# A change to a kernel

A Trainium2 kernel in raw Bass. Each change is traced through the code before it is run; then its result is given, and at the end why.

## The inputs

From the reference program:

~~~python
D_MODEL = 1024
BATCH = 1
SEQ = 128
DEPTH = 1
DEC_BATCH = 1
DEC_SEQ = 128
PAST_LEN = 128
GRID_W = 64
N_HEADS_ATT = 8
N_KV_HEADS = 2
GQA_GROUP = N_HEADS_ATT // N_KV_HEADS
DH_ATT = 64
D_ATT = N_HEADS_ATT * DH_ATT
ROPE_THETA = 10000.0
Q_BLOCK = 128
N_HEADS_M = 4
DH_M = 128
D_M = N_HEADS_M * DH_M
CHUNK = 128
D_MIX = D_ATT + D_M
N_GATE_COLS = 4 * N_HEADS_M
P_IN = D_ATT + 2 * N_KV_HEADS * DH_ATT + 4 * D_M + N_GATE_COLS
N_EXPERTS = 64
TOP_K = 8
N_GROUPS = 8
TOPK_GROUPS = 4
D_EXPERT = 256
ROUTED_SCALE = 2.5
TOKEN_BLOCK = 128
EPS = 1e-6
NEG_INIT = -1e30
kernel_name = "hybrid_mlstm_gqa_moe_diffusion_step"
_drawn_inputs = setup_inputs
def setup_inputs(seed: int = 0) -> dict:
    key = jax.random.key(seed)
    ks = jax.random.split(key, 32)
    nrm = lambda i, shape, s=1.0: jax.random.normal(ks[i], shape, jnp.float32) * s
    d = D_MODEL
    return {
        "x_prompt": nrm(0, (BATCH, SEQ, d)),
        "x_sample": nrm(1, (DEC_BATCH, DEC_SEQ, d)),
        "cache_attn_k": nrm(2, (DEC_BATCH, DEPTH, N_KV_HEADS, PAST_LEN, DH_ATT)),
        "cache_attn_v": nrm(3, (DEC_BATCH, DEPTH, N_KV_HEADS, PAST_LEN, DH_ATT)),
        "state_mlstm_c": nrm(4, (DEC_BATCH, DEPTH, 2, N_HEADS_M, DH_M, DH_M), 0.1),
        "state_mlstm_n": nrm(5, (DEC_BATCH, DEPTH, 2, N_HEADS_M, DH_M), 0.1),
        "state_mlstm_m": nrm(6, (DEC_BATCH, DEPTH, 2, N_HEADS_M), 0.5),
        "c": nrm(7, (DEC_BATCH, d)),
        "c_ctx": nrm(8, (d,)),
        "w_mod": nrm(9, (DEPTH, d, 6 * d), 0.3 * d ** -0.5),
        "b_mod": nrm(10, (DEPTH, 6 * d), 0.02),
        "norm1_w": 1.0 + nrm(11, (DEPTH, d), 0.05),
        "norm2_w": 1.0 + nrm(12, (DEPTH, d), 0.05),
        "w_in": nrm(13, (DEPTH, d, P_IN), d ** -0.5),
        "q_norm_w": 1.0 + nrm(14, (DEPTH, DH_ATT), 0.05),
        "k_norm_w": 1.0 + nrm(15, (DEPTH, DH_ATT), 0.05),
        "b_gates": nrm(16, (DEPTH, 2, 2, N_HEADS_M), 0.1) + jnp.array([0.0, 3.0], jnp.float32)[None, :, None, None],
        "m_norm_w": 1.0 + nrm(17, (DEPTH, D_M), 0.05),
        "w_out": nrm(18, (DEPTH, D_MIX, d), D_MIX ** -0.5),
        "router_w": nrm(19, (DEPTH, d, N_EXPERTS), d ** -0.5),
        "router_bias": nrm(20, (DEPTH, N_EXPERTS), 0.01),
        "w_gate": nrm(21, (DEPTH, N_EXPERTS, d, D_EXPERT), d ** -0.5),
        "w_up": nrm(22, (DEPTH, N_EXPERTS, d, D_EXPERT), d ** -0.5),
        "w_down": nrm(23, (DEPTH, N_EXPERTS, D_EXPERT, d), D_EXPERT ** -0.5),
        "ws_gate": nrm(24, (DEPTH, d, D_EXPERT), d ** -0.5),
        "ws_up": nrm(25, (DEPTH, d, D_EXPERT), d ** -0.5),
        "ws_down": nrm(26, (DEPTH, D_EXPERT, d), D_EXPERT ** -0.5),
    }
def setup_inputs(seed=0):
    import zlib
    import numpy as np
    out = dict(_drawn_inputs(seed))
    spreads = {}
    factors = {'cache_attn_k': 4.052,
     'cache_attn_v': 4.055,
     'state_mlstm_c': 5.06,
     'state_mlstm_n': 8.0,
     'state_mlstm_m': 7.33,
     'q_norm_w': 8.0,
     'm_norm_w': 8.0,
     'router_bias': 2.764}
    for name, (base, spread) in spreads.items():
        noise = np.random.default_rng([zlib.crc32(name.encode()), seed]).standard_normal(out[name].shape)
        drawn = base * np.exp(spread * noise) if base else spread * noise
        out[name] = __import__('jax').numpy.asarray(drawn.astype(out[name].dtype))
    for name, factor in factors.items():
        out[name] = (out[name] * factor).astype(out[name].dtype)
    return out
~~~

## The kernel

This version passes the check below. Parts that the changes do not touch are left out, as marked.

~~~python
from contextlib import ExitStack
import numpy as np
import concourse.bass as bass
from concourse import mybir
F32 = mybir.dt.float32
F32R = mybir.dt.float32r
I32 = mybir.dt.int32
ALU = mybir.AluOpType
ACT = mybir.ActivationFunctionType
AX = mybir.AxisListType
P = 128
NST = 2
D = 1024
KD = D // P
NH, NKV, DH = 8, 2, 64
GQ = NH // NKV
NM, DM = 4, 128
NE, TOPK, NG, TOPG = 64, 8, 8, 4
GE = NE // NG
FE = 256
# ... lines 21 to 28 left out
CHUNKS = [(0, 512), (512, 272), (784, 512), (1296, 512), (1808, 512), (2320, 512)]
HEADS = [[0, 2, 4, 6, 1, 3, 5, 7], [0, 2, 1, 3, 4, 6, 5, 7]]
ROWS = 40
CAP = 64
ROUNDS = NST * P // CAP
EW = KD * FE
# ... lines 35 to 41 stand in the diff
    ctx = ExitStack()
    with ctx:
        early = ExitStack()
        late = ExitStack()
        def sb(name, shape, dt=F32, where=ctx):
            return where.enter_context(nc.sbuf_tensor(name, shape, dt))
        def sem(name):
            return ctx.enter_context(nc.semaphore(name))
        def bc(ap, axis, shape):
            return ap.unsqueeze(axis).to_broadcast(shape)
        bank = [ctx.enter_context(nc.psum_tensor(f"bank{b}", [P, 512], F32)) for b in range(8)]
        filled = [sem(f"bank{b}_filled") for b in range(8)]
# ... lines 54 to 70 stand in the diff
            before[name] = n_drain[b]
            n_fill[b] += 1
            n_drain[b] += reads
            where[name], fills[name], drains[name] = b, n_fill[b], n_drain[b]
        def claim(name):
            if before[name]:
                nc.tensor.wait_ge(drained[where[name]], before[name])
            return bank[where[name]]
        def complete(name, ins):
            ins.then_inc(filled[where[name]], 1)
        def product(eng, name):
            eng.wait_ge(filled[where[name]], fills[name])
            return bank[where[name]]
        def drain(name, ins):
            ins.then_inc(drained[where[name]], 1)
        def evacuated(eng, name):
            eng.wait_ge(drained[where[name]], drains[name])
# ... lines 88 to 92 left out
        xt = sb("xt", [P, NST, D])
        over_hT = ExitStack()
        mixed_hi = sb("mixed_hi", [P, KD, NST * P], F32R, where=over_hT)
# ... lines 96 to 103 stand in the diff
        ones = sb("ones", [P, P])
        ccol = sb("ccol", [P, NST, KD])
# ... lines 106 to 113 stand in the diff
        acol2 = sb("acol2", [P, KD, NST])
        ss = sb("ss", [P, 2, NST])
        rstd = sb("rstd", [P, 2, NST])
        table_load = sb("table_load", [P, 1])
        xn = sb("xn", [P, KD * NST * P])
# ... lines 119 to 122 left out
        c0 = sb("c0", [P, 2 * NM, DM], where=early)
# ... lines 124 to 128 left out
        xnv = xn[:, :].rearrange("p (s k q) -> p s k q", s=NST, k=KD)
        pw = xn
        ptT = gb[:, :, :].rearrange("p a (h q) -> p a h q", h=NH)
        xlo = sb("xlo", [P, KD, NST * P], F32R, where=early)
# ... lines 133 to 143 left out
        m0 = sb("m0", [ROWS, 1], where=early)
        mlast = sb("mlast", [ROWS, 2], where=early)
        cols = sb("cols", [P, 4, ROWS], where=early)
# ... lines 147 to 149 left out
        xhi = sb("xhi", [P, KD, NST * P], F32R, where=over_dk)
# ... lines 151 to 162 left out
        ws = sb("ws", [P, SLOT], where=late)
        before_tok = sb("before_tok", [P, P], where=late)
        iota = sb("iota", [P, CAP], where=late)
        hhi = sb("hhi", [P, NST, KD, P], F32R, where=late)
        hlo = sb("hlo", [P, NST, KD, P], F32R, where=late)
# ... lines 168 to 199 left out
        x_loaded, c_loaded, col_loaded = sem("x_loaded"), sem("c_loaded"), sem("col_loaded")
        chunk_loaded = [sem(f"chunk_loaded{i}") for i in range(4)]
        chunk_used = sem("chunk_used")
# ... lines 203 to 212 stand in the diff
        qk_ms, qk_sd = sem("qk_ms"), sem("qk_sd")
# ... lines 214 to 241 left out
        def then_wait(eng, key, s, ins):
            seen[key] += 1
            ins.then_inc(s, 1)
            eng.wait_ge(s, seen[key])
# ... lines 246 to 252 stand in the diff
        mod_first = {}
# ... lines 254 to 265 stand in the diff
                last_use.append(f"pj{what}_1")
                if lo == 512:
                    loads.append([(w_in[:, :, 512:768], 0, 272), (w_in[:, :, 2816:2832], 256, 272)])
                else:
                    src = lo if lo < 512 else lo - 16
# ... lines 271 to 277 left out
        def proj_weights(c):
            w = CHUNKS[c][1]
# ... lines 280 to 286 stand in the diff
            base = (proj_chunk[c] % 4) * CH
            return w_rest_over[:, base:base + KD * w].rearrange("p (k n) -> p k n", k=KD)
# ... lines 289 to 294 stand in the diff
            eng.tensor_tensor(wout_lo[:, v, :], wout[:, v, :], wout_hi[:, v, :].bitcast(F32),
                              ALU.subtract).then_inc(wout_rest, 1)
        def expert_tiles(s):
            base = s * SLOT
# ... lines 299 to 306 left out
        def _(sp):
# ... lines 308 to 312 left out
            def load_chunk(i):
                if i >= 4:
                    chunk_free(i - 4)
                for src, off, w in loads[i]:
                    kk, n = src.shape[1], src.shape[2]
                    dst = chunk(i)[:, 0:kk * w].rearrange("p (k n) -> p k n", k=kk)[:, :, off:off + n]
# ... lines 319 to 328 stand in the diff
                load_chunk(i)
            def load_gate(s, e):
                sp.dma_start(ring[:, s * SLOT:s * SLOT + EW], gate_dram[e]).then_inc(g_loaded[s], 16)
# ... lines 332 to 338 left out
            load_gate(1, 1)
# ... lines 340 to 347 stand in the diff
# ... lines 348 to 390 left out
        def _(pool):
            def chain(ins):
                then_wait(pool, "pool", pool_done, ins)
            chain(pool.memset(ident[:, :], 0.0))
# ... lines 395 to 408 stand in the diff
# ... lines 409 to 411 left out
            pool.dma_start(bg[:, :, :, :].rearrange("p a b c -> p (a b c)"),
                           t["b_gates"][0].rearrange("a b c -> (a b c)").partition_broadcast(P)).then_inc(ml_loaded, 16)
            chain(pool.memset(m0[:, :], NEG))
# ... lines 415 to 424 stand in the diff
                               pattern=[[1, P]], channel_multiplier=-1).then_inc(const_masks, 1)
            pool.affine_select(out=mask[:, 1, :], in_=mask[:, 1, :], compare_op=ALU.is_ge, fill=NEG, base=0,
# ... lines 427 to 432 stand in the diff
# ... lines 433 to 467 left out
        def _(pe):
            mm = nc.tensor.matmul
# ... lines 470 to 506 stand in the diff
                for b in range(4):
                    ps = claim(f"{prefix}{b}")
                    for k in range(4):
# ... lines 510 to 536 stand in the diff
                    pe.wait_ge(qk_loaded, 16 * 6)
                ps = claim(f"aq{s}")
# ... lines 539 to 542 left out
                for g in range(NKV):
                    for n in range(s + 1):
                        src = kdup[:, n, g, :, :].rearrange("p a d -> p (a d)")
# ... lines 546 to 635 left out
            def m_out_transposes(s):
                pe.wait_ge(hm_ready, s + 1)
                ps = claim(f"hm{s}")
# ... lines 639 to 654 stand in the diff
            for q in range(2):
                ins = nc.tensor.transpose(ps[0:ROWS, q * P:q * P + P], gi[:, q, :], ident[:, :])
# ... lines 657 to 668 left out
            project(4)
            qk_transposes(1)
# ... lines 671 to 684 stand in the diff
# ... lines 685 to 687 left out
# ... lines 688 to 694 stand in the diff
            complete("nT", ins)
# ... lines 696 to 701 left out
            for s in range(NST):
                evacuated(pe, f"hm{s}")
                for n in range(2):
                    ps = claim(f"y{s}_{n}")
                    tok, w = slice(s * P, s * P + P), slice(512 * n, 512 * n + 512)
                    for k in range(KD):
                        if (s, n, k) == (0, 1, KD - 3):
                            m_out_transposes(1)
                        mm(ps[:, :], mixed_hi[:, k, tok], wout_hi[:, k, w], start=(k == 0), stop=False)
# ... lines 711 to 717 stand in the diff
# ... lines 718 to 879 left out
            with pe.If(cnt > overflow_at):
# ... lines 881 to 885 left out
                pe.sem_inc(all_done, 2)
# ... lines 887 to 895 stand in the diff
                for s in range(NST):
                    if i == 0:
# ... lines 898 to 904 stand in the diff
                for n in (1, 3):
                    ps = product(act, f"{prefix}{n}")
                    for i in range(4):
                        k = 4 * (n // 2) + i
                        ins = A(hT[:, k, P:2 * P], ps[:, i * P:i * P + P], ACT.Identity,
                                bias=b[:, 0, k, 1:2], scale=a[:, k, 1:2])
                    drain(f"{prefix}{n}", ins)
            def copy_out(name, dst, cols_=slice(0, 512), src_shape=None, **kw_):
                ps = product(act, name)
                src = ps[:, cols_]
# ... lines 915 to 937 stand in the diff
            def softmax_exp(s):
                nk = (s + 1) * P
                per = 512 // nk
                for h in range(NH):
# ... lines 942 to 947 left out
                    ins = A(pw[:, h * nk:(h + 1) * nk], bank[where[name]][:, (h % per) * nk:(h % per + 1) * nk], ACT.Exp,
                            bias=mx[:, s, h:h + 1], scale=DH ** -0.5, accum_out=rs[:, s, h:h + 1])
                    if h % per == per - 1:
                        drain(name, ins)
                act.wait_ge(drained[where[f"s{s}_{NH // per - 1}"]], drains[f"s{s}_{NH // per - 1}"])
# ... lines 953 to 962 stand in the diff
            proj_out(2)
            act.wait_ge(qk_ms, 2)
            A(rsq[:, :], ssq[:, :], ACT.Sqrt).then_inc(qk_sd, 1)
# ... lines 966 to 973 left out
            for d in range(2):
                r0 = 32 * d
                A(rows[r0:r0 + 8, 5, :], rows[r0:r0 + 8, 3, :], ACT.Exp, bias=mlast[r0:r0 + 8, 0:1])
# ... lines 977 to 995 stand in the diff
                    A(dec[:, d, :, :], dec[:, d, :, :], ACT.Exp).then_inc(dexp_ready, 1)
            def head_root(s):
                act.wait_ge(h_ms, s + 1)
                A(hss[:, 1, :], hss[:, 0, :], ACT.Sqrt).then_inc(h_sd, 1)
            def heads_transposed(s):
                ps = product(act, f"hm{s}")
                drain(f"hm{s}", A(mixed_hi[:, 4:8, s * P:s * P + P], ps[:, :].rearrange("p (a b) -> p a b", a=4), ACT.Copy))
# ... lines 1003 to 1009 stand in the diff
            copy_out("pv0", mixed_hi[:, 0:4, 0:P], slice(0, 512), (("p (a b) -> p a b",), dict(a=4)))
# ... lines 1011 to 1018 left out
            for s in range(NST):
                evacuated(act, f"pj5_{s}")
                A(og[:, s, :], og[:, s, :], ACT.Sigmoid).then_inc(o_sig, 1)
            decay_exp(1)
# ... lines 1023 to 1030 stand in the diff
                    ins = A(kw[:, d, h, :], ps[:, h * DM:h * DM + DM], ACT.Copy,
                            scale=cols[:, 3, 32 * d + NM + h:32 * d + NM + h + 1])
                drain(f"in_{d}", ins)
# ... lines 1034 to 1046 left out
            A(sc[:, :, :].rearrange("p s e -> p (s e)"), ps[:, 0:2 * NE], ACT.Sigmoid).then_inc(score_ready, 1)
            act.wait_ge(score_ready, 1)
            act.sem_inc(drained[where["rt"]], 1)
# ... lines 1050 to 1056 stand in the diff
                for q in range(4):
                    act.wait_ge(x_filled, group * 4 + (q + 1))
                    A(xe[:, 2 * q:2 * q + 2, :], bank[(7, 4, 5, 7)[q]][:, :].rearrange("p (a b) -> p a b", a=2),
                      ACT.Copy).then_inc(x_copied, 1)
# ... lines 1061 to 1087 left out
        def _(dve):
            V = nc.vector
            def chain(ins):
                then_wait(dve, "dve", dve_done, ins)
# ... lines 1092 to 1097 left out
            def token_norm(i):
                dve.wait_ge(sq_ready, 2 * (i + 1))
                V.tensor_scalar(ss[:, i, :], ss[:, i, :], 1.0 / D, EPS, ALU.mult, ALU.add).then_inc(ms_ready, 1)
# ... lines 1101 to 1115 stand in the diff
                                       in1=bc(ncol[:, i, :], 2, [P, KD, NST]), op0=ALU.add, op1=ALU.mult).then_inc(ready, 1)
                dve.wait_ge(ready, 1)
            def layer_input(prefix, a, b):
                for n in (0, 2):
                    ps = product(dve, f"{prefix}{n}")
                    for i in range(4):
                        k = 4 * (n // 2) + i
# ... lines 1123 to 1143 stand in the diff
                drain(f"pj{c}_0", V.tensor_copy(proj[:, 0, lo:lo + w], ps[:, 0:w]))
# ... lines 1145 to 1188 left out
                drain("gatesT", V.tensor_copy(rows[:, 2, :], ps[0:ROWS, P:2 * P]))
# ... lines 1190 to 1247 left out
            def heads_out(s):
# ... lines 1249 to 1286 left out
                V.tensor_scalar(hss[:, 0, :], hss[:, 0, :], 1.0 / DM, EPS, ALU.mult, ALU.add).then_inc(h_ms, 1)
                dve.wait_ge(h_sd, s + 1)
                chain(V.reciprocal(hss[:, 1, :], hss[:, 1, :]))
# ... lines 1290 to 1301 stand in the diff
            for q in range(2):
                for s in range(NST):
                    dst = gi[:, q, :].rearrange("p (d r) -> p d r", r=8)[:, 0::4, 4 * s:4 * s + 4]
# ... lines 1305 to 1311 stand in the diff
            double_keys(0)
            proj_out(2)
# ... lines 1314 to 1317 left out
            ps = product(dve, "ak0")
# ... lines 1319 to 1327 stand in the diff
            qk_norm(1)
# ... lines 1329 to 1331 left out
            proj_out(4)
# ... lines 1333 to 1345 stand in the diff
                for h in range(NM):
# ... lines 1347 to 1357 left out
            drain("km1", V.tensor_scalar(kmT[:, :, :].rearrange("p a b -> p (a b)"), ps[:, :], DM ** -0.5, None, ALU.mult))
            mixed_rest("pv0", 0)
            rest_of_wout(dve, 0)
            mixed_rest("pv1", 1)
            decay_logs(1)
# ... lines 1363 to 1369 stand in the diff
            dve.wait_ge(o_sig, 2)
            mixed_rest("hm0", 0)
# ... lines 1372 to 1412 left out
            V.sem_inc(chosen_ready, 1)
            for s in range(NST):
# ... lines 1415 to 1423 stand in the diff
# ... lines 1424 to 1510 left out
    tok = np.arange(P)
# ... lines 1512 to 1514 left out
    for axis, where in enumerate((tok // GRID_W, tok % GRID_W)):
# ... lines 1516 to 1535 left out
~~~

## The check

Each version is built for the chip and then run in the instruction-level simulator with its race detector on. The run must end, and the outputs must be finite and agree with the reference within bounds. A version can fail by a data race, a semaphore race, a deadlock, NaN or inf, wrong values, a read of memory that it has not written, or a refusal by the build. The simulator fills memory that was never written with NaN and refuses most reads of bytes that still belong to an earlier tile.

## Change 1, to the kernel above

~~~diff
--- before.py
+++ after.py
@@ -35,7 +35,10 @@
 SLOT = 3 * EW
 NSLOT = 4
 CT = 4
-BROW = P // CT * (CT - 1) + NST
+MR = P // CT * (CT - 1) + NST
+MW = D // CT
+MODS = ("A0", "A1", "g1", "m0", "m1", "g2")
+ORDER = [1, 0, 2, 3, 4, 5]
 SPANS = [(1, 4), (4, 8), (8, NE // 4 - 1)]
 CH = 4096
 def build(nc, t, o, overflow_at=CAP):
@@ -54,17 +57,18 @@
         drained = [sem(f"bank{b}_drained") for b in range(8)]
         def banks(text):
             return [(name, int(b), 1) for name, b in (item.split(":") for item in text.split())]
-        plan = banks("rA0_0:4 rA0_1:5 cA0:6 xT0:0 xT1:1 xT2:2 xT3:3 rA1_0:7 rA1_1:4 cA1:5 "
-                     "pj0_0:0 pj0_1:1 pj1_0:2 pj1_1:3 pj2_0:0 pj2_1:1 gatesT:5 pj3_0:2 pj3_1:3 aq0:6 ak0:7 "
-                     "s0_0:4 s0_1:5 rg1_0:6 rg1_1:7 cols:2 pj4_0:0 pj4_1:1 aq1:5 ak1:6 qm0:2 km0:3 rm0_0:7 rm0_1:4 "
-                     "s1_0:0 s1_1:1 s1_2:2 s1_3:3 cM0:5 pt0_0:4 pt0_1:6 st0:7 pj5_0:5 pj5_1:4 rm1_0:0 rm1_1:1 "
+        plan = banks("bT:6 xT0:0 xT1:1 xT2:2 xT3:3 rA0:4 cA0:5 rA1:6 cA1:7 "
+                     "pj1_0:4 pj1_1:5 pj0_0:2 pj0_1:3 pj2_0:0 pj2_1:1 gatesT:5 pj3_0:2 pj3_1:3 aq0:6 ak0:7 "
+                     "s0_0:4 s0_1:5 rg1:6 cols:2 pj4_0:0 pj4_1:1 aq1:5 ak1:6 qm0:2 km0:3 rm0:7 "
+                     "s1_0:0 s1_1:1 s1_2:2 s1_3:3 cM0:5 pt0_0:4 pt0_1:6 st0:7 pj5_0:5 pj5_1:4 rm1:0 "
                      "bm0_0:6 bm0_1:7 pv0:2 cM1:0 pt1_0:1 pt1_1:3 pt1_2:4 pt1_3:5 "
-                     "qm1:7 km1:0 pv1:1 nd0_0:2 nd0_1:3 den0:4 st1:5 bm1_0:6 bm1_1:7 c0:0 c1:1 rg2_0:6 rg2_1:7 in_0:2 in_1:3 "
+                     "qm1:7 km1:0 pv1:1 nd0_0:2 nd0_1:3 den0:4 st1:5 bm1_0:6 bm1_1:7 c0:0 c1:1 rg2:6 in_0:2 in_1:3 "
                      "gg1_0:4 gg1_1:5 gg1_2:6 gg1_3:7 nT:0 nd1_0:1 nd1_1:2 den1:3 hm0:4 y0_0:5 y0_1:6 hm1:7 "
                      "y1_0:0 y1_1:4 gg2_0:1 gg2_1:2 gg2_2:3 gg2_3:7 x2T0:5 x2T1:6 x2T2:0 x2T3:4 rt:5")
         plan += [("hb0_0", 6, 2), ("hb0_1", 4, 2), ("hb1_0", 0, 2), ("hb1_1", 1, 2), ("sg", 2, 1),
                  ("pos", 7, 1)]
-        plan = [(name, b, 2 if name in ("pv0", "pv1", "hm0", "hm1") else reads) for name, b, reads in plan]
+        plan = [(name, b, 2 if name in ("pv0", "pv1", "hm0", "hm1", "xT0", "xT1", "xT2", "xT3") else reads)
+                for name, b, reads in plan]
         where, fills, drains, before = {}, {}, {}, {}
         n_fill, n_drain = [0] * 8, [0] * 8
         for name, b, reads in plan:
@@ -96,8 +100,8 @@
         over_hT.close()
         hT = sb("hT", [P, KD, NST * P])
         gb = sb("gb", [P, NST, D])
-        rsb = sb("rsb", [BROW + 1, 2, D])
-        pick = sb("pick", [BROW + 1, NST, P])
+        rsb = sb("rsb", [MR, len(MODS), MW])
+        brow = sb("brow", [MR, 2, MW])
         rw = sb("rw", [P, KD, NE])
         rb = sb("rb", [P, NE])
         ident = sb("ident", [P, P])
@@ -106,8 +110,10 @@
         cexp = sb("cexp", [P, NST, KD])
         crec = sb("crec", [P, NST, KD])
         csil = sb("csil", [P, KD, P // CT])
-        bcol = sb("bcol", [P, 6, KD])
-        ncol = sb("ncol", [P, 2, KD])
+        bnr = sb("bnr", [8 * KD, P])
+        bnc = sb("bnc", [P, 8 * KD])
+        bcol = bnc[:, 0:6 * KD].rearrange("p (j k) -> p j k", j=6)
+        ncol = bnc[:, 6 * KD:8 * KD].rearrange("p (j k) -> p j k", j=2)
         modc = sb("modc", [P, 2, KD, NST])
         acol = sb("acol", [P, KD, NST])
         modc2 = sb("modc2", [P, 2, KD, NST])
@@ -203,10 +209,11 @@
         wout_loaded = sem("wout_loaded")
         qk_loaded, grow_loaded, ml_loaded, cm_loaded = sem("qk_loaded"), sem("grow_loaded"), sem("ml_loaded"), sem("cm_loaded")
         wsg_loaded, ws_loaded, rt_loaded = sem("wsg_loaded"), sem("ws_loaded"), sem("rt_loaded")
-        consts, const_masks, pick_ready = sem("consts"), sem("const_masks"), sem("pick_ready")
+        consts, const_masks, brow_clear = sem("consts"), sem("const_masks"), sem("brow_clear")
         late_consts = sem("late_consts")
         c_exp, c_silu = sem("c_exp"), sem("c_silu")
         x_upper, x_rest, w_upper, w_rest = sem("x_upper"), sem("x_rest"), sem("w_upper"), sem("w_rest")
+        pool_rest = sem("pool_rest")
         wout_upper, wout_rest = sem("wout_upper"), sem("wout_rest")
         sq_ready, ms_ready, sd_ready, xn_ready = sem("sq_ready"), sem("ms_ready"), sem("sd_ready"), sem("xn_ready")
         ab_ready, ab2_ready = sem("ab_ready"), sem("ab2_ready")
@@ -246,7 +253,7 @@
         def chunk(c, *dims):
             return ring[:, (c % 4) * CH:(c % 4 + 1) * CH]
         w_mod = t["w_mod"][0].rearrange("(p k) n -> p k n", k=KD)
-        w_in = t["w_in"][0].rearrange("(p k) n -> p k n", k=KD)
+        w_in = t["w_in"][0].rearrange("(k p) n -> p k n", k=KD)
         loads = []
         def mod_loads(q):
             return [[(w_mod[:, 4 * a:4 * a + 4, D * q:D * q + D], 0, D)] for a in range(2)]
@@ -254,12 +261,12 @@
         proj_chunk = {}
         last_use = []
         used = 0
-        for what in ("A0", "A1", 0, 1, 2, 3, "g1", 4, "m0", 5, "m1", "g2"):
+        for what in ("A0", "A1", 1, 0, 2, 3, "g1", 4, "m0", 5, "m1", "g2"):
             if isinstance(what, str):
                 mod_first[what] = len(loads)
-                loads += mod_loads(("A0", "A1", "g1", "m0", "m1", "g2").index(what))
+                loads += mod_loads(MODS.index(what))
                 used += 1
-                last_use += [used, f"r{what}_1"]
+                last_use += [used, f"r{what}"]
             else:
                 lo, w = CHUNKS[what]
                 proj_chunk[what] = len(loads)
@@ -280,7 +287,7 @@
             return chunk(proj_chunk[c])[:, 0:KD * w].rearrange("p (k n) -> p k n", k=KD)
         def proj_upper(c):
             w = CHUNKS[c][1]
-            base = (c % 2) * CH
+            base = (ORDER.index(c) % 2) * CH
             return w_upper_over[:, base:base + KD * w].rearrange("p (k n) -> p k n", k=KD)
         def proj_rest(c):
             w = CHUNKS[c][1]
@@ -289,6 +296,10 @@
         wout_hi = w_rest_over[:, 2 * CH:4 * CH].rearrange("p (k n) -> p k n", k=KD)
         wout_lo = w_upper_over[:, :].rearrange("p (k n) -> p k n", k=KD)
         assert {mod_first["g2"] % 4, mod_first["g2"] % 4 + 1} == {0, 1}
+        def rest_of_weights(eng, c):
+            eng.wait_ge(w_upper, ORDER.index(c) + 1)
+            eng.tensor_tensor(proj_rest(c), proj_weights(c), proj_upper(c).bitcast(F32),
+                              ALU.subtract).then_inc(pool_rest if c == 1 else w_rest, 1)
         def rest_of_wout(eng, half):
             eng.wait_ge(wout_upper, half + 1)
             v = slice(4 * half, 4 * half + 4)
@@ -319,10 +330,9 @@
                     sp.dma_start(dst, src).then_inc(chunk_loaded[i % 4], 16)
             sp.dma_start(ccol[:, 0, :], t["c_ctx"].rearrange("(p k) -> p k", k=KD)).then_inc(c_loaded, 16)
             sp.dma_start(ccol[:, 1, :], t["c"][0].rearrange("(p k) -> p k", k=KD)).then_inc(c_loaded, 16)
+            sp.dma_start(xt[:, 0, :], t["x_prompt"][0]).then_inc(x_loaded, 16)
+            sp.dma_start(xt[:, 1, :], t["x_sample"][0]).then_inc(x_loaded, 16)
             for i in range(N_LOADS):
-                if i == mod_first["A1"]:
-                    sp.dma_start(xt[:, 0, :], t["x_prompt"][0]).then_inc(x_loaded, 16)
-                    sp.dma_start(xt[:, 1, :], t["x_sample"][0]).then_inc(x_loaded, 16)
                 if i == mod_first["g2"]:
                     product(sp, "pj5_1")
                     sp.dma_start(wout, t["w_out"][0].rearrange("(k p) n -> p k n", p=P)).then_inc(wout_loaded, 16)
@@ -340,8 +350,10 @@
             load_up(0, 0)
             load_down(0, 0)
             product(sp, "den1")
-            sp.dma_start(ws[:, 0:EW], t["ws_gate"][0].rearrange("(p k) f -> p (k f)", k=KD)).then_inc(wsg_loaded, 16)
-            sp.dma_start(ws[:, EW:2 * EW], t["ws_up"][0].rearrange("(p k) f -> p (k f)", k=KD)).then_inc(ws_loaded, 16)
+            sp.dma_start(ws[:, 0:EW].rearrange("p (k f) -> p k f", k=KD),
+                         t["ws_gate"][0].rearrange("(k p) f -> p k f", k=KD)).then_inc(wsg_loaded, 16)
+            sp.dma_start(ws[:, EW:2 * EW].rearrange("p (k f) -> p k f", k=KD),
+                         t["ws_up"][0].rearrange("(k p) f -> p k f", k=KD)).then_inc(ws_loaded, 16)
             product(sp, "y1_1")
             sp.wait_ge(state_out, 16 * 6)
             sp.wait_ge(drained[where["y1_1"]], drains["y1_1"])
@@ -395,14 +407,7 @@
             pool.affine_select(out=ident[:, :], in_=ident[:, :], compare_op=ALU.not_equal, fill=1.0, base=0,
                                pattern=[[-1, P]], channel_multiplier=1).then_inc(consts, 1)
             pool.memset(ones[:, :], 1.0).then_inc(consts, 1)
-            chain(pool.memset(pick[:, :, :], 0.0))
-            for s in range(NST):
-                for r in [P // CT * c + s for c in range(CT)] + [BROW]:
-                    ins = pool.affine_select(out=pick[:, s, :], in_=pick[:, s, :], compare_op=ALU.not_equal, fill=1.0,
-                                             base=-r, pattern=[[0, P]], channel_multiplier=1)
-                    if r != BROW:
-                        chain(ins)
-                ins.then_inc(pick_ready, 1)
+            pool.memset(brow[:, :, :], 0.0).then_inc(brow_clear, 1)
             pool.dma_start(wqk[:, 0, :], t["q_norm_w"][0].partition_broadcast(P)).then_inc(qk_loaded, 16)
             pool.dma_start(wqk[:, 1, :], t["k_norm_w"][0].partition_broadcast(P)).then_inc(qk_loaded, 16)
             pool.dma_start(rope[:, :, :], t["rope"]).then_inc(qk_loaded, 16)
@@ -415,10 +420,14 @@
             for d in range(2):
                 pool.dma_start(m0[32 * d + NM:32 * d + 2 * NM, :],
                                t["state_mlstm_m"][0, 0, d].rearrange("(h a) -> h a", a=1)).then_inc(ml_loaded, 16)
+            pool.wait_ge(brow_clear, 1)
             for g in range(2):
-                pool.dma_start(rsb[BROW:BROW + 1, g, :],
-                               t["b_mod"][0:1, (3 * g + 2) * D:(3 * g + 3) * D]).then_inc(grow_loaded, 16)
-            pool.dma_start(rw[:, :, :], t["router_w"][0].rearrange("(p k) e -> p k e", k=KD)).then_inc(rt_loaded, 16)
+                for c in range(CT):
+                    r = P // CT * c
+                    lo = (3 * g + 2) * D + MW * c
+                    pool.dma_start(brow[r:r + NST, g, :],
+                                   t["b_mod"][0, lo:lo + MW].partition_broadcast(NST)).then_inc(grow_loaded, 16)
+            pool.dma_start(rw[:, :, :], t["router_w"][0].rearrange("(k p) e -> p k e", k=KD)).then_inc(rt_loaded, 16)
             pool.dma_start(rb[:, :], t["router_bias"][0].partition_broadcast(P)).then_inc(rt_loaded, 16)
             chain(pool.memset(mask[:, :, :], 0.0))
             pool.affine_select(out=mask[:, 0, :], in_=mask[:, 0, :], compare_op=ALU.is_ge, fill=NEG, base=0,
@@ -427,6 +436,7 @@
                                pattern=[[-1, P]], channel_multiplier=1).then_inc(const_masks, 1)
             pool.dma_start(n0r[:, :], t["state_mlstm_n"][0, 0].rearrange("a h d -> (a h) d")).then_inc(cm_loaded, 16)
             pool.dma_start(c0[:, :, :], t["state_mlstm_c"][0, 0].rearrange("a h d e -> d (a h) e")).then_inc(cm_loaded, 16)
+            rest_of_weights(pool, 1)
             pool.wait_ge(kout_ready, 1)
             pool.dma_start(o["new_attn_k"][0, 0].rearrange("h t d -> t h d"),
                            proj[:, 0, KA:VA].rearrange("p (h d) -> p h d", h=NKV)).then_inc(state_out, 16)
@@ -470,37 +480,37 @@
             def chunk_ready(i):
                 pe.wait_ge(chunk_loaded[i % 4], need[i])
             def mod_rows(name):
-                ps = [claim(f"r{name}_{n}") for n in range(2)]
+                ps = claim(f"r{name}")
                 for a in range(2):
                     i = mod_first[name] + a
                     chunk_ready(i)
                     w = chunk(i).rearrange("p (k n) -> p k n", k=CT)
-                    for n in range(2):
+                    for k in range(CT):
                         for c in range(CT):
                             r = P // CT * c
-                            ins = mm(ps[n][r:r + P // CT, :], csil[:, 4 * a + c, :], w[:, c, 512 * n:512 * n + 512],
-                                     start=(a == 0), stop=(a == 1))
-                        if a == 1:
-                            complete(f"r{name}_{n}", ins)
+                            ins = mm(ps[r:r + P // CT, 0:MW], csil[:, CT * a + k, :], w[:, k, MW * c:MW * c + MW],
+                                     start=(a == 0 and k == 0), stop=(a == 1 and k == CT - 1))
                     if a == 0:
                         ins.then_inc(chunk_used, 1)
-            def mod_columns(name, buf):
-                evacuated(pe, f"r{name}_0")
-                evacuated(pe, f"r{name}_1")
+                complete(f"r{name}", ins)
+            def mod_columns(name):
+                evacuated(pe, f"r{name}")
                 prod = f"c{name}" if name[0] == "A" else f"cM{name[1]}"
                 ps = claim(prod)
-                for k in range(KD):
-                    ins = mm(ps[:, NST * k:NST * k + NST], rsb[0:BROW, buf, k::KD], pick[0:BROW, :, 0],
-                             start=True, stop=True)
+                for j in range(MW // P):
+                    ins = nc.tensor.transpose(ps[:, P * j:P * j + MR], rsb[:, MODS.index(name), P * j:P * j + P],
+                                              ident[0:MR, 0:MR])
                 complete(prod, ins)
-            def mod_spread(name, buf):
-                evacuated(pe, f"r{name}_0")
-                evacuated(pe, f"r{name}_1")
-                pe.wait_ge(grow_loaded, 32)
+            def mod_spread(name):
+                evacuated(pe, f"r{name}")
                 for s in range(NST):
                     for n in range(2):
                         ps = claim(f"g{name}_{2 * s + n}")
-                        ins = mm(ps[:, :], pick[:, s, :], rsb[:, buf, 512 * n:512 * n + 512], start=True, stop=True)
+                        for c in (2 * n, 2 * n + 1):
+                            r = P // CT * c + s
+                            ins = mm(ps[:, MW * (c - 2 * n):MW * (c - 2 * n + 1)],
+                                     ident[0:MR, r:r + 1].to_broadcast([MR, P]), rsb[:, MODS.index(name), :],
+                                     start=True, stop=True)
                         complete(f"g{name}_{2 * s + n}", ins)
             def transpose_tokens(prefix, ready, count):
                 pe.wait_ge(ready, count)
@@ -510,27 +520,35 @@
                         ins = nc.tensor.transpose(ps[:, k * P:k * P + P], xnv[:, b % 2, 4 * (b // 2) + k, :], ident[:, :])
                     complete(f"{prefix}{b}", ins)
             def project(c):
-                lo, w = CHUNKS[c]
-                chunk_ready(proj_chunk[c])
-                if c:
-                    pe.wait_ge(x_upper, 1)
-                    pe.wait_ge(x_rest, 1)
-                    pe.wait_ge(w_upper, c)
-                    pe.wait_ge(w_rest, c)
-                wv = proj_weights(c)
-                for s in range(NST):
-                    ps = claim(f"pj{c}_{s}")
+                w = CHUNKS[c][1]
+                pe.wait_ge(w_upper, ORDER.index(c) + 1)
+                ps = [claim(f"pj{c}_{s}") for s in range(NST)]
+                def with_upper(s):
                     tok = slice(s * P, s * P + P)
                     for k in range(KD):
-                        if c == 0:
-                            if k % 4 == 0:
-                                evacuated(pe, f"xT{s + k // 2}")
-                            ins = mm(ps[:, 0:w], hT[:, k, tok], wv[:, k, :], start=(k == 0), stop=(k == KD - 1))
-                            continue
-                        mm(ps[:, 0:w], xhi[:, k, tok], proj_upper(c)[:, k, :], start=(k == 0), stop=False)
-                        mm(ps[:, 0:w], xhi[:, k, tok], proj_rest(c)[:, k, :], start=False, stop=False)
-                        ins = mm(ps[:, 0:w], xlo[:, k, tok], proj_upper(c)[:, k, :], start=False, stop=(k == KD - 1))
+                        mm(ps[s][:, 0:w], xhi[:, k, tok], proj_upper(c)[:, k, :], start=(k == 0), stop=False)
+                    if c == 1:
+                        pe.wait_ge(x_rest, s + 1)
+                    for k in range(KD):
+                        mm(ps[s][:, 0:w], xlo[:, k, tok], proj_upper(c)[:, k, :], start=False, stop=False)
+                def with_rest(s):
+                    for k in range(KD):
+                        ins = mm(ps[s][:, 0:w], xhi[:, k, s * P:s * P + P], proj_rest(c)[:, k, :], start=False,
+                                 stop=(k == KD - 1))
                     complete(f"pj{c}_{s}", ins)
+                if c == 1:
+                    for s in range(NST):
+                        pe.wait_ge(x_upper, s + 1)
+                        with_upper(s)
+                    pe.wait_ge(pool_rest, 1)
+                    for s in range(NST):
+                        with_rest(s)
+                    return
+                with_upper(0)
+                pe.wait_ge(w_rest, ORDER.index(c))
+                with_rest(0)
+                with_upper(1)
+                with_rest(1)
             def qk_transposes(s):
                 pe.wait_ge(qk_ready, s + 1)
                 if s == 1:
@@ -639,16 +657,18 @@
                 for h in range(NM):
                     ins = nc.tensor.transpose(ps[:, h * P:h * P + P], hs[:, s, h * DM:h * DM + DM], ident[:, :])
                 complete(f"hm{s}", ins)
+            pe.wait_ge(consts, 2)
+            pe.wait_ge(col_loaded, 48)
+            ps = claim("bT")
+            complete("bT", nc.tensor.transpose(ps[:, 0:8 * KD], bnr[:, :], ident[0:8 * KD, 0:8 * KD]))
             pe.wait_ge(c_silu, 1)
-            pe.wait_ge(pick_ready, 2)
+            transpose_tokens("xT", xn_ready, 2)
             mod_rows("A0")
-            mod_columns("A0", 0)
-            pe.wait_ge(consts, 2)
-            transpose_tokens("xT", xn_ready, 2)
+            mod_columns("A0")
             mod_rows("A1")
-            mod_columns("A1", 1)
+            mod_columns("A1")
+            project(1)
             project(0)
-            project(1)
             project(2)
             pe.wait_ge(gates_in, 1)
             ps = claim("gatesT")
@@ -671,14 +691,14 @@
             m_transposes(0)
             mod_rows("m0")
             scores(1)
-            mod_columns("m0", 1)
+            mod_columns("m0")
             weight_transposes(0)
             m_scores(0)
             project(5)
             mod_rows("m1")
             m_max_rows(0)
             attend(0)
-            mod_columns("m1", 1)
+            mod_columns("m1")
             weight_transposes(1)
             m_transposes(1)
             attend(1)
@@ -688,7 +708,7 @@
             m_state()
             mod_rows("g2")
             m_initial()
-            mod_spread("g1", 0)
+            mod_spread("g1")
             evacuated(pe, "den0")
             ps = claim("nT")
             ins = nc.tensor.transpose(ps[0:NH, 0:P], dens[:, 1, :], ident[:, :])
@@ -711,7 +731,7 @@
                         mm(ps[:, :], mixed_hi[:, k, tok], wout_lo[:, k, w], start=False, stop=False)
                         ins = mm(ps[:, :], xlo[:, k, tok], wout_hi[:, k, w], start=False, stop=(k == KD - 1))
                     complete(f"y{s}_{n}", ins)
-            mod_spread("g2", 1)
+            mod_spread("g2")
             transpose_tokens("x2T", xn_ready, 4)
             pe.wait_ge(rt_loaded, 32)
             ps = claim("rt")
@@ -887,9 +907,9 @@
         @block.scalar
         def _(act):
             A = nc.scalar.activation
-            act.dma_start(bcol[:, :, :], t["b_mod"][0].rearrange("(j p k) -> p j k", j=6, k=KD)).then_inc(col_loaded, 16)
-            act.dma_start(ncol[:, 0, :], t["norm1_w"][0].rearrange("(p k) -> p k", k=KD)).then_inc(col_loaded, 16)
-            act.dma_start(ncol[:, 1, :], t["norm2_w"][0].rearrange("(p k) -> p k", k=KD)).then_inc(col_loaded, 16)
+            act.dma_start(bnr[0:6 * KD, :], t["b_mod"][0].rearrange("(r q) -> r q", q=P)).then_inc(col_loaded, 16)
+            act.dma_start(bnr[6 * KD:7 * KD, :], t["norm1_w"][0].rearrange("(r q) -> r q", q=P)).then_inc(col_loaded, 16)
+            act.dma_start(bnr[7 * KD:8 * KD, :], t["norm2_w"][0].rearrange("(r q) -> r q", q=P)).then_inc(col_loaded, 16)
             act.wait_ge(c_loaded, 32)
             A(cexp[:, :, :], ccol[:, :, :], ACT.Exp, scale=-1.0).then_inc(c_exp, 1)
             def token_norm(i):
@@ -898,7 +918,7 @@
                         act.wait_ge(x_loaded, 32)
                     else:
                         act.wait_ge(x1_ready, 2 * (s + 1))
-                    A(xnv[:, s, :, :], xt[:, s, :], ACT.Square, accum_out=ss[:, i, s:s + 1]).then_inc(sq_ready, 1)
+                    A(xn[:, s * D:s * D + D], xt[:, s, :], ACT.Square, accum_out=ss[:, i, s:s + 1]).then_inc(sq_ready, 1)
                 act.wait_ge(ms_ready, i + 1)
                 A(rstd[:, i, :], ss[:, i, :], ACT.Sqrt).then_inc(sd_ready, 1)
             def layer_input(prefix, a, b):
@@ -915,23 +935,29 @@
                 if src_shape:
                     src = src.rearrange(*src_shape[0], **src_shape[1])
                 drain(name, A(dst, src, ACT.Copy, **kw_))
-            def rows_out(name, buf):
-                ps = product(act, f"r{name}_1")
-                drain(f"r{name}_1", A(rsb[0:BROW, buf, 512:1024], ps[0:BROW, :], ACT.Copy))
-            rows_out("A0", 0)
-            token_norm(0)
-            rows_out("A1", 1)
-            act.wait_ge(ab_ready, 1)
-            layer_input("xT", acol, modc)
-            for b in (0, 2):
-                evacuated(act, f"xT{b}")
-            act.wait_ge(drained[where["xT3"]], drains["xT3"])
-            A(xhi[:, :, :], hT[:, :, :], ACT.Copy).then_inc(x_upper, 1)
+            def rows_out(name):
+                ps = product(act, f"r{name}")
+                drain(f"r{name}", A(rsb[:, MODS.index(name), :], ps[0:MR, 0:MW], ACT.Copy))
             def upper_weights(c):
                 act.wait_ge(chunk_loaded[proj_chunk[c] % 4], need[proj_chunk[c]])
-                if c > 2:
-                    product(act, f"pj{c - 2}_1")
+                if ORDER.index(c) >= 2:
+                    product(act, f"pj{ORDER[ORDER.index(c) - 2]}_1")
                 A(proj_upper(c), proj_weights(c), ACT.Copy).then_inc(w_upper, 1)
+            token_norm(0)
+            rows_out("A0")
+            upper_weights(1)
+            act.wait_ge(ab_ready, 1)
+            for s in range(NST):
+                for b in (s, s + 2):
+                    ps = product(act, f"xT{b}")
+                    for i in range(4):
+                        k = 4 * (b // 2) + i
+                        ins = A(xhi[:, k, s * P:s * P + P], ps[:, i * P:i * P + P], ACT.Identity,
+                                bias=modc[:, 0, k, s:s + 1], scale=acol[:, k, s:s + 1])
+                ins.then_inc(x_upper, 1)
+                act.wait_ge(x_upper, s + 1)
+                for b in (s, s + 2):
+                    act.sem_inc(drained[where[f"xT{b}"]], 1)
             def proj_out(c):
                 lo, w = CHUNKS[c]
                 copy_out(f"pj{c}_1", proj[:, 1, lo:lo + w], slice(0, w))
@@ -953,10 +979,10 @@
                 act.sem_inc(p_exp, 1)
             def evacuated_pt0():
                 act.wait_ge(filled[where["pt0_1"]], fills["pt0_1"])
-            upper_weights(1)
+            upper_weights(0)
+            proj_out(1)
             upper_weights(2)
             proj_out(0)
-            proj_out(1)
             upper_weights(3)
             act.wait_ge(qk_ms, 1)
             A(rsq[:, :], ssq[:, :], ACT.Sqrt).then_inc(qk_sd, 1)
@@ -977,19 +1003,17 @@
             A(rows[:, 6, :], rows[:, 6, :], ACT.Exp, scale=-1.0)
             A(rows[:, 7, :], rows[:, 4, :], ACT.Exp, bias=m0[:, :]).then_inc(rows_exp, 1)
             softmax_exp(0)
-            rows_out("g1", 0)
             upper_weights(5)
             proj_out(4)
             copy_out("aq1", qT[:, :, :].rearrange("p a b -> p (a b)"))
             copy_out("qm0", qmT[:, :, :].rearrange("p a b -> p (a b)"))
-            rows_out("m0", 1)
+            rows_out("m0")
             for b in range(2):
                 copy_out(f"pt0_{b}", ptT[:, 0, 4 * b:4 * b + 4, :].rearrange("p a b -> p (a b)"))
             softmax_exp(1)
             copy_out("st0", stS[:, :, :].rearrange("p a b -> p (a b)"))
             proj_out(5)
-            product(act, "cM0")
-            rows_out("m1", 1)
+            rows_out("m1")
             def decay_exp(s):
                 for d in range(2):
                     act.wait_ge(dlog_ready, 2 * s + d + 1)
@@ -1003,7 +1027,7 @@
             def upper_wout(half):
                 if half == 0:
                     act.wait_ge(wout_loaded, 16)
-                    product(act, "rm1_1")
+                    product(act, "rm1")
                 v = slice(4 * half, 4 * half + 4)
                 A(wout_hi[:, v, :], wout[:, v, :], ACT.Copy).then_inc(wout_upper, 1)
             decay_exp(0)
@@ -1023,8 +1047,6 @@
             head_root(0)
             for d in range(2):
                 copy_out(f"c{d}", cst[:, NM * d:NM * d + NM, :].rearrange("p a b -> p (a b)"))
-            product(act, "cM1")
-            rows_out("g2", 1)
             for d in range(2):
                 ps = product(act, f"in_{d}")
                 for h in range(NM):
@@ -1050,7 +1072,7 @@
             for s in range(NST):
                 for a in range(2):
                     ps = product(act, f"hb{s}_{a}")
-                    drain(f"hb{s}_{a}", A(hhi[:, s, 4 * a:4 * a + 4, :], ps[:, :].rearrange("p (a b) -> p a b", a=4), ACT.Copy))
+                    drain(f"hb{s}_{a}", A(hhi[:, s, :, 64 * a:64 * a + 64], ps[:, :].rearrange("p (q k) -> p k q", k=KD), ACT.Copy))
             ps = product(act, "sg")
             drain("sg", A(ssil[:, :, :], ps[:, :].rearrange("p (a b) -> p a b", a=JF), ACT.Silu))
             def gathered(group):
@@ -1101,15 +1123,17 @@
                 dve.wait_ge(sd_ready, i + 1)
                 chain(V.reciprocal(rstd[:, i, :], rstd[:, i, :]))
                 for s in range(NST):
-                    V.tensor_scalar(xnv[:, s, :, :], xt[:, s, :].rearrange("t (p k) -> t k p", k=KD),
+                    V.tensor_scalar(xn[:, s * D:s * D + D], xt[:, s, :],
                                     rstd[:, i, s:s + 1], None, ALU.mult).then_inc(xn_ready, 1)
-            def rows_out(name, buf):
-                ps = product(dve, f"r{name}_0")
-                drain(f"r{name}_0", V.tensor_copy(rsb[0:BROW, buf, 0:512], ps[0:BROW, :]))
+            def gate_rows_out(name):
+                ps = product(dve, f"r{name}")
+                drain(f"r{name}", V.tensor_tensor(rsb[:, MODS.index(name), :], ps[0:MR, 0:MW], brow[:, name == "g2", :], ALU.add))
             def mod_vector(name, q, j, mc):
                 ps = product(dve, name)
-                drain(name, V.tensor_tensor(mc[:, q, :, :], ps[:, 0:KD * NST].rearrange("p (k s) -> p k s", k=KD),
-                                            bc(bcol[:, j, :], 2, [P, KD, NST]), ALU.add))
+                out = mc[:, q, :, :].rearrange("p (c j) s -> p c j s", j=MW // P)
+                src = ps[:, 0:MW].rearrange("p (j c r) -> p c j r", j=MW // P, c=CT)[:, :, :, 0:NST]
+                bias = bcol[:, j, :].rearrange("p (c j) -> p c j", j=MW // P)
+                drain(name, V.tensor_tensor(out, src, bc(bias, 3, [P, CT, MW // P, NST]), ALU.add))
             def mod_scale(name, i, mc, ac, ready):
                 evacuated(dve, name)
                 V.scalar_tensor_tensor(out=ac[:, :, :], in0=mc[:, 1, :, :], scalar=1.0,
@@ -1123,21 +1147,29 @@
                         ins = V.tensor_scalar(hT[:, k, 0:P], ps[:, i * P:i * P + P],
                                               a[:, k, 0:1], b[:, 0, k, 0:1], ALU.mult, ALU.add)
                     drain(f"{prefix}{n}", ins)
-            rows_out("A0", 0)
-            dve.wait_ge(col_loaded, 48)
+            ps = product(dve, "bT")
+            drain("bT", V.tensor_copy(bnc[:, :], ps[:, 0:8 * KD]))
+            token_norm(0)
+            evacuated(dve, "bT")
             mod_vector("cA0", 0, 0, modc)
-            token_norm(0)
-            rows_out("A1", 1)
+            ps = product(dve, "rA1")
+            drain("rA1", V.tensor_copy(rsb[:, 1, :], ps[0:MR, 0:MW]))
             mod_vector("cA1", 1, 1, modc)
             evacuated(dve, "cA0")
             mod_scale("cA1", 0, modc, acol, ab_ready)
-            layer_input("xT", acol, modc)
-            dve.wait_ge(x_upper, 1)
-            V.tensor_tensor(xlo[:, :, :], hT[:, :, :], xhi[:, :, :].bitcast(F32), ALU.subtract).then_inc(x_rest, 1)
-            def rest_of_weights(c):
-                dve.wait_ge(w_upper, c)
-                V.tensor_tensor(proj_rest(c), proj_weights(c), proj_upper(c).bitcast(F32),
-                                ALU.subtract).then_inc(w_rest, 1)
+            for s in range(NST):
+                for b in (s, s + 2):
+                    ps = product(dve, f"xT{b}")
+                    for i in range(4):
+                        k = 4 * (b // 2) + i
+                        ins = V.tensor_scalar(hT[:, k, s * P:s * P + P], ps[:, i * P:i * P + P],
+                                              acol[:, k, s:s + 1], modc[:, 0, k, s:s + 1], ALU.mult, ALU.add)
+                    drain(f"xT{b}", ins)
+                for b in (s, s + 2):
+                    evacuated(dve, f"xT{b}")
+                dve.wait_ge(x_upper, s + 1)
+                V.tensor_tensor(xlo[:, :, s * P:s * P + P], hT[:, :, s * P:s * P + P],
+                                xhi[:, :, s * P:s * P + P].bitcast(F32), ALU.subtract).then_inc(x_rest, 1)
             def proj_out(c):
                 lo, w = CHUNKS[c]
                 ps = product(dve, f"pj{c}_0")
@@ -1290,12 +1322,11 @@
                 chain(V.tensor_tensor(out, out, bc(hss[:, 1, :], 2, [P, NM, DM]), ALU.mult))
                 chain(V.tensor_tensor(hs[:, s, :], hs[:, s, :], mw[:, :], ALU.mult))
                 V.tensor_tensor(hs[:, s, :], hs[:, s, :], og[:, s, :], ALU.mult).then_inc(hm_ready, 1)
-            rest_of_weights(1)
-            rest_of_weights(2)
-            proj_out(0)
+            rest_of_weights(dve, 0)
             V.memset(rows[:, :, :], 0.0)
             chain(V.memset(gi[:, :, :], 0.0))
             proj_out(1)
+            rest_of_weights(dve, 2)
             dve.wait_ge(ml_loaded, 48)
             evacuated(dve, "pj1_0")
             evacuated(dve, "pj1_1")
@@ -1305,7 +1336,8 @@
                     src = proj[:, s, GT:QM].rearrange("p (q d h) -> p q d h", q=2, d=2)[:, q]
                     ins = V.tensor_tensor(dst, src, bg[:, q, :, :], ALU.add)
             ins.then_inc(gates_in, 1)
-            rest_of_weights(3)
+            proj_out(0)
+            rest_of_weights(dve, 3)
             qk_mean_square(0)
             qk_norm(0)
             V.sem_inc(kout_ready, 1)
@@ -1319,9 +1351,10 @@
             for g in range(NKV):
                 ins = V.tensor_copy(kT[:, g, 0, :], ps[:, 2 * g * P:2 * g * P + P])
             drain("ak0", ins)
-            rest_of_weights(4)
+            rest_of_weights(dve, 4)
             softmax_max(0)
-            rows_out("g1", 0)
+            dve.wait_ge(grow_loaded, 128)
+            gate_rows_out("g1")
             ps = product(dve, "cols")
             V.tensor_copy(cols[:, :, :].rearrange("p a b -> p (a b)"), ps[:, 0:4 * ROWS])
             drain("cols", V.tensor_copy(n0c[:, :], ps[:, 4 * ROWS:4 * ROWS + NH]))
@@ -1333,13 +1366,11 @@
             copy_out("ak1", kT[:, :, :, :].rearrange("p a b c -> p (a b c)"))
             ps = product(dve, "km0")
             drain("km0", V.tensor_scalar(kmT[:, :, :].rearrange("p a b -> p (a b)"), ps[:, :], DM ** -0.5, None, ALU.mult))
-            rest_of_weights(5)
-            rows_out("m0", 1)
+            rest_of_weights(dve, 5)
             softmax_max(1)
             mod_vector("cM0", 0, 3, modc2)
             softmax_norm(1)
             proj_out(5)
-            rows_out("m1", 1)
             product(dve, "pj5_1")
             evacuated(dve, "cols")
             for d in range(2):
@@ -1363,7 +1394,7 @@
             dve.wait_ge(mw_loaded, 16)
             dve.wait_ge(o_sig, 1)
             heads_out(0)
-            rows_out("g2", 1)
+            gate_rows_out("g2")
             decay_scores(1)
             ps = product(dve, "nT")
             drain("nT", V.tensor_copy(nst[:, :], ps[0:NH, 0:P]))
@@ -1415,9 +1446,9 @@
                 for a in range(2):
                     ps = product(dve, f"hb{s}_{a}")
                     dve.wait_ge(drained[where[f"hb{s}_{a}"]], drains[f"hb{s}_{a}"] - 1)
-                    v = slice(4 * a, 4 * a + 4)
-                    ins = V.tensor_tensor(hlo[:, s, v, :], ps[:, :].rearrange("p (a b) -> p a b", a=4),
-                                          hhi[:, s, v, :].bitcast(F32), ALU.subtract)
+                    v = slice(64 * a, 64 * a + 64)
+                    ins = V.tensor_tensor(hlo[:, s, :, v], ps[:, :].rearrange("p (q k) -> p k q", k=KD),
+                                          hhi[:, s, :, v].bitcast(F32), ALU.subtract)
                     drain(f"hb{s}_{a}", ins)
             evacuated(dve, "hb1_1")
             V.sem_inc(hhi_ready, 1)
~~~

### Trace

1. Hunks in order.
- Constants: `MR`=98, `MW`=256, `MODS`, `ORDER`=[1,0,2,3,4,5].
- Plan: one bank per `r*`, new `bT:6`, and `xT0..3` with two reads each.
- SBUF: `rsb` [98,6,256]; new `brow`, `bnr`, `bnc`; `pick` goes.
- Semaphores: `brow_clear` and `pool_rest`.
- Layout: `w_in`, router and shared weights read as `(k p)`.
- Load order and `proj_upper` slots follow `ORDER`; x loads first.
- Pool: clears `brow`, runs eight bias DMAs and takes the rest of chunk 1.
- PE: `mod_rows`, `mod_columns`, `mod_spread`, `project` and the start order.
- ACT and DVE: both read every `xT` bank. Rows, biases and `hb` copies are reshaped.

2. Space, per partition. Old: `rsb` 8192 + `pick` 1024 + columns 256 = 9472 bytes. New: 6144 + `brow` 2048 + `bnr` 512 + `bnc` 256 = 8960. The total shrinks.

3. Does one bank hold four accumulation groups safely in `mod_rows`? Rows r = 0, 32, 64, 96 are four quadrants. `start=(a == 0 and k == 0)` fires once per quadrant, and the last matmul has a=1, k=3. The Trainium skill's PSUM page says a first matmul clears bits per bank and written quadrant, so the groups are independent. 32 rows each fill 0..127, so `ps[0:MR, 0:MW]` is written.

4. Do the columns land right? For j=1, c=3, s=1, the transpose puts row 97 at column 128+97=225. `"p (j c r) -> p c j r"` reads 128+96+1=225. The feature is 768+128+p, so k=7=2·3+1, as `(c j)` gives. `bnr` row 8j+k holds features 128k+q of part j, and the transposed `bnc` agrees. `evacuated(dve, "bT")` precedes the first `mod_vector`.

5. Gate rows. `pool.wait_ge(brow_clear, 1)` orders the memset before the DMAs. 2·4 DMAs give 128, matching `dve.wait_ge(grow_loaded, 128)`. In `mod_spread`, n=1 takes c=2,3 at columns 0 and 256. The second start clears bits only and nothing accumulates there. The index `name == "g2"` is 0 or 1, an ordinary Python integer value.

6. Feature layout. `xn` is now natural, so the transpose gives feature 128k+p, matching `(k p)` in `w_in`, router and shared weights. Experts need 8q+k: for a=1, `"p (q k) -> p k q"` puts 512+8u+k at q=64+u, in slice 64..127, and the DVE half uses the same slice. `w_mod` and `csil` keep `(p k)`.

7. Weight buffers. Loads: A0 0,1; A1 2,3; pj1 4; pj0 5; pj2 6; pj3 7; g1 8,9; pj4 10; m0 11,12; pj5 13; m1 14,15; g2 16,17. 16%4=0 satisfies the assertion. Upper slots for 1,0,2,3 are 0,1,0,1. `upper_weights(2)` waits for `pj1_1`, and `upper_weights(3)` for `pj0_1`. Rest slot 2 passes from pj2 to pj4: `w_upper` reaching 5 needs `pj2_1`, which closes the overwrite.

8. Counts. `w_rest` reaches 1..5 for chunks 0,2,3,4,5, and `project` waits `ORDER.index(c)`, which is 1..5. Chunk 1 uses `pool_rest`, with one writer. `x_upper` and `x_rest` reach 2, and `project(1)` waits 1 and then 2 on each.

9. Can the start deadlock? PE takes `bT` once `consts`=2 and `col_loaded`=48. DVE copies it, then both engines run `token_norm(0)`. PE fills xT0..3 and rA0. ACT drains rA0, PE makes cA0, then rA1 after `bT` is drained. DVE drains rA1, then cA0 and cA1, and raises `ab_ready`. ACT's `upper_weights(1)` needs chunk 0 freed, which PE's first `chunk_used` gives. No cycle. Pool reaches `rest_of_weights(pool, 1)` before `kout_ready`, so `project(1)` can finish.

10. Later bank order. Bank 4: rA0, pj1_0, s0_0, pt0_0. Bank 6: bT, rA1, aq0, rg1, ak1. Bank 7: cA1, ak0, rm0, st0. Bank 0: xT0, pj2_0, pj4_0, s1_0, rm1, cM1. These agree with the printed PE order. `rg2` is drained after `heads_out(0)`, before gg1_2 claims bank 6.

11. Are the two readers of `xT0` kept apart? ACT waits `ab_ready`, then `product(act, "xT0")`, then reads `ps[:, i * P:i * P + P]`. DVE returns from `mod_scale` on that same `ab_ready`, then `product(dve, "xT0")` and reads the same columns. Both walk banks 0,2 then 1,3. ACT's `sem_inc` on `drained` comes after both banks. DVE's `evacuated` follows its own reads of both, and no `drains - 1` wait stands before them, unlike in the `hb` loop. For s=0, nothing orders ACT's bank 0 read against DVE's.

12. Does reading alone excuse it? The PSUM page says hardware does not arbitrate. Two different engines on one bank and quadrant raise a collision, reads against reads included, and colliding readers mostly get wrong data. The replaced code gave even banks to DVE and odd banks to ACT, so this overlap is new. All 128 partitions are touched, so no quadrant separates the engines. Whether the simulator models read against read is not printed.

13. Consumers of `xhi`, `xlo` and `hT`. xlo waits `evacuated` on both banks and `x_upper` s+1. PE waits `x_upper` and `x_rest` per s. Bank 2's claim for `pj0_0` waits for both drains. These close.

14. `qk_mean_square(0)` reads `proj` after the moved `proj_out(0)`. Its waits are left out, so nothing rests on it.

15. Weighing. Layouts, counts, space and bank order close. The one fault is the unordered pair of readers on each `xT` bank. Its first chance is bank 0, right after `ab_ready`, when both engines start from the same event. The forecast is a PSUM bank conflict, reported as a data race. The doubt is that a detector which ignores pairs of reads would let the version pass.

Verdict before the run: it fails with a data race (chance of passing: 48 in 100).

### Result

The version failed with a data race.

~~~text
PsumBankConflict: PSUM bank conflict (core 0): Activation READ(bank0) and the earlier DVE READ(bank0) both use PSUM bank 0, partitions 0-31, and nothing orders them: the earlier instruction is DVE instruction #17 and engine Activation is only synchronized with DVE instructions through #13.
Prior Instruction I-6512 : DVE TensorScalarPtr out=[dt.float32@hT_set+768:[[2048, 128], [1, 128]]] in=[dt.float32@bank0_set+384:[[512, 128], [1, 128]], dt.float32@acol_set+6:[[16, 128], [1, 1]], dt.float32@modc_set+6:[[32, 128], [1, 1]]] op0=AluOpType.mult reverse0=False op1=AluOpType.add reverse1=False apply_transpose=False is_tensor_scalar_addr=False is_scalar_tensor_tensor=False is_tensor_tensor_scan=False negate_second_output=False  update:S[bank0_drained]++1
Current Instruction I-5933 : ACT Activation wait:S[bank0_filled]>=1 out=[dt.float32r@xhi_set:[[2048, 128], [1, 128]]] in=[dt.float32@bank0_set:[[512, 128], [1, 128]], dt.float32@modc_set:[[32, 128], [1, 1]], dt.float32@acol_set:[[16, 128], [1, 1]], 0] func=ActivationFunctionType.Identity 
~~~

## Trying a fix

Step 11 found it: DVE #17 reads bank0 columns from 384 into hT, and ACT I-5933 reads bank0 into xhi, with only `bank0_filled` before it. DVE needs ACT's increment on `drained` first, the `drains - 1` wait of the `hb` loop, for all four xT banks.

~~~diff
--- before.py
+++ after.py
@@ -1161,4 +1161,5 @@
                 for b in (s, s + 2):
                     ps = product(dve, f"xT{b}")
+                    dve.wait_ge(drained[where[f"xT{b}"]], drains[f"xT{b}"] - 1)
                     for i in range(4):
                         k = 4 * (b // 2) + i
~~~

Each xT tile is the first in its bank, so the wait is for 1, which only ACT's `sem_inc` after `x_upper` can supply; DVE's own increment follows the wait. PE still waits for 2. ACT's waits before that `sem_inc`, among them `ab_ready`, filled banks and chunk 4, are all independent of these reads, so no cycle forms. The remaining risk is a later fault that the early stop hid, such as a left-out wait of `qk_mean_square(0)` with the moved `proj_out(0)`. Chance of passing: 77 in 100.

The patched version passed the check.

The pass confirms that ordering DVE's reads behind ACT's clears the conflict and that no other fault stops the run; the patched version was not run on a chip. The patch cures the fault. It gives up DVE's reads of a pair of banks while ACT still reads that pair. Waiting in ACT's loop for DVE's drains instead is another place. "with only `bank0_filled` before it" is too narrow: `act.wait_ge(ab_ready, 1)` also precedes that read, but orders only earlier DVE work.

## Why change 1 failed

The deciding rule is in the message and on the Trainium skill's PSUM page: two engines on one bank and quadrant need an order between them, reads included. Before the change the split of banks protected these lines, with 0 and 2 for DVE and 1 and 3 for ACT. A chip would be exposed too: that page measured overlapping ScalarE and VectorE reads raising `PSUM_COLLISION` and mostly returning wrong data. This kernel was not run on a chip.

The trace in hindsight. Step 11 decided it, with the right cause. Step 9 gives one order wrongly: "DVE drains rA1, then cA0 and cA1". The code runs `mod_vector("cA0", 0, 0, modc)` first, then the `rA1` copy, then `cA1`. The absence of a cycle still holds, and the patched version ran to its end. The result settles step 12's doubt: the checker does report a read against a read. Steps 6, 10 and 14 lean in part on left-out lines: the `hb` producers, parts of the PE order, and the `qk_mean_square` waits.

To carry over. When a change makes both ScalarE and VectorE consume the same PSUM bank in the same 32-partition quadrant, look for a wait that orders their reads against each other; a shared wait on the bank's fill does not, and two reads collide as well.
